# A change to a kernel

A Trainium2 kernel in Tile. Each change is traced through the code before it is run; then its result is given, and at the end why.

## The reference

~~~python
import math
import jax, jax.numpy as jnp
from jax import lax
import numpy as np
D_MODEL = 1024
BATCH = 1
SEQ = 512
DEPTH = 1
D_RNN = D_MODEL // 2
N_RNN_BLOCKS = 8
RNN_BLOCK = D_RNN // N_RNN_BLOCKS
CONV_WIDTH = 4
CONV_LEFT = 2
LRU_C = 8.0
N_ATTN_HEADS = 8
HEAD_DIM = 64
D_ATTN = N_ATTN_HEADS * HEAD_DIM
DILATED_PATTERNS = ((128, 1), (512, 4), (2048, 16))
Q_BLOCK = 128
N_BUCKETS = 32
MAX_DISTANCE = 1024
D_MIX = D_RNN + D_ATTN
D_IN = 2 * D_RNN + 3 * D_ATTN
D_FF = 4 * D_MODEL
EPS = 1e-6
NEG_INF = -1e30
kernel_name = "hybrid_rglru_dilated_attn_block"
def rms_norm(x, g):
    xf = x.astype(jnp.float32)
    y = xf * lax.rsqrt(jnp.mean(xf * xf, axis=-1, keepdims=True) + EPS)
    return (y * g.astype(jnp.float32)).astype(x.dtype)
def t5_bucket(rel):
    nb = N_BUCKETS // 2
    max_exact = nb // 2
    ret = jnp.where(rel > 0, nb, 0)
    n = jnp.abs(rel)
    nf = jnp.maximum(n, 1).astype(jnp.float32)
    large = max_exact + (jnp.log(nf / max_exact) / math.log(MAX_DISTANCE / max_exact)
                         * (nb - max_exact)).astype(jnp.int32)
    large = jnp.minimum(large, nb - 1)
    return ret + jnp.where(n < max_exact, n, large)
def centred_depthwise_conv(x, w, b):
    S = x.shape[1]
    xp = jnp.pad(x, ((0, 0), (CONV_LEFT, CONV_WIDTH - 1 - CONV_LEFT), (0, 0)))
    y = b
    for k in range(CONV_WIDTH):
        y = y + xp[:, k:k + S] * w[k]
    return y
def rg_lru(x, wa, ba, wx, bx, lam, reverse):
    B, S, _ = x.shape
    xb = x.reshape(B, S, N_RNN_BLOCKS, RNN_BLOCK)
    r = jax.nn.sigmoid((jnp.einsum('bsnc,ncd->bsnd', xb, wa).reshape(B, S, D_RNN) + ba).astype(jnp.float32))
    i = jax.nn.sigmoid((jnp.einsum('bsnc,ncd->bsnd', xb, wx).reshape(B, S, D_RNN) + bx).astype(jnp.float32))
    log_a = -LRU_C * jax.nn.softplus(-lam.astype(jnp.float32)) * r
    a = jnp.exp(log_a)
    b_in = jnp.sqrt(-jnp.expm1(2.0 * log_a)) * (i * x.astype(jnp.float32))
    def combine(c1, c2):
        a1, b1 = c1
        a2, b2 = c2
        return a1 * a2, a2 * b1 + b2
    _, h = lax.associative_scan(combine, (a, b_in), reverse=reverse, axis=1)
    return h
def dilated_attention(q, k, v, rel_bias):
    B, S, H, Dh = q.shape
    nb = S // Q_BLOCK
    scale = Dh ** -0.5
    pats = []
    for window, dil in DILATED_PATTERNS:
        half = window // (2 * dil)
        offs = jnp.arange(-half, half + 1, dtype=jnp.int32) * dil
        bias = rel_bias[t5_bucket(offs)].astype(jnp.float32).T
        pats.append((offs, bias))
    q_blocks = q.reshape(B, nb, Q_BLOCK, H, Dh).transpose(1, 0, 2, 3, 4)
    def one_block(args):
        qb, n = args
        pos = n * Q_BLOCK + jnp.arange(Q_BLOCK, dtype=jnp.int32)
        outs, lses = [], []
        for offs, bias in pats:
            kpos = pos[:, None] + offs[None, :]
            valid = (kpos >= 0) & (kpos < S)
            kidx = jnp.clip(kpos, 0, S - 1)
            kg = k[:, kidx]
            vg = v[:, kidx]
            logits = jnp.einsum('bqhd,bqjhd->bhqj', qb, kg).astype(jnp.float32) * scale
            logits = logits + bias[None, :, None, :]
            logits = jnp.where(valid[None, None], logits, NEG_INF)
            lse = jax.nn.logsumexp(logits, axis=-1)
            p = jnp.exp(logits - lse[..., None])
            outs.append(jnp.einsum('bhqj,bqjhd->bqhd', p.astype(v.dtype), vg).astype(jnp.float32))
            lses.append(lse)
        w = jax.nn.softmax(jnp.stack(lses, axis=0), axis=0)
        w = jnp.transpose(w, (0, 1, 3, 2))[..., None]
        o = jnp.sum(w * jnp.stack(outs, axis=0), axis=0)
        return o.astype(q.dtype)
    out = lax.map(one_block, (q_blocks, jnp.arange(nb, dtype=jnp.int32)))
    return out.transpose(1, 0, 2, 3, 4).reshape(B, S, H * Dh)
def setup_inputs(seed: int = 0) -> dict:
    key = jax.random.key(seed)
    ks = jax.random.split(key, 24)
    f32 = jnp.float32
    def nrm(k, shape, s):
        return jax.random.normal(k, shape, f32) * s
    def gain(k, shape):
        return 1.0 + 0.02 * jax.random.normal(k, shape, f32)
    def lam(k):
        u = jax.random.uniform(k, (DEPTH, D_RNN), f32, minval=0.9, maxval=0.999)
        s = u ** (1.0 / LRU_C)
        return jnp.log(s) - jnp.log1p(-s)
    return {
        "x": jax.random.normal(ks[0], (BATCH, SEQ, D_MODEL), f32),
        "attn_norm_g": gain(ks[1], (DEPTH, D_MODEL)),
        "w_in": nrm(ks[2], (DEPTH, D_MODEL, D_IN), D_MODEL ** -0.5),
        "conv_w": nrm(ks[3], (DEPTH, CONV_WIDTH, D_RNN), CONV_WIDTH ** -0.5),
        "conv_b": nrm(ks[4], (DEPTH, D_RNN), 0.01),
        "lru_wa_fwd": nrm(ks[5], (DEPTH, N_RNN_BLOCKS, RNN_BLOCK, RNN_BLOCK), RNN_BLOCK ** -0.5),
        "lru_ba_fwd": nrm(ks[6], (DEPTH, D_RNN), 0.01),
        "lru_wx_fwd": nrm(ks[7], (DEPTH, N_RNN_BLOCKS, RNN_BLOCK, RNN_BLOCK), RNN_BLOCK ** -0.5),
        "lru_bx_fwd": nrm(ks[8], (DEPTH, D_RNN), 0.01),
        "lru_lam_fwd": lam(ks[9]),
        "lru_wa_bwd": nrm(ks[10], (DEPTH, N_RNN_BLOCKS, RNN_BLOCK, RNN_BLOCK), RNN_BLOCK ** -0.5),
        "lru_ba_bwd": nrm(ks[11], (DEPTH, D_RNN), 0.01),
        "lru_wx_bwd": nrm(ks[12], (DEPTH, N_RNN_BLOCKS, RNN_BLOCK, RNN_BLOCK), RNN_BLOCK ** -0.5),
        "lru_bx_bwd": nrm(ks[13], (DEPTH, D_RNN), 0.01),
        "lru_lam_bwd": lam(ks[14]),
        "rel_bias": nrm(ks[15], (N_BUCKETS, N_ATTN_HEADS), 0.5),
        "norm_rnn_g": gain(ks[16], (DEPTH, D_RNN)),
        "norm_attn_g": gain(ks[17], (DEPTH, D_ATTN)),
        "w_out": nrm(ks[18], (DEPTH, D_MIX, D_MODEL), D_MIX ** -0.5),
        "mlp_norm_g": gain(ks[19], (DEPTH, D_MODEL)),
        "w_up": nrm(ks[20], (DEPTH, D_MODEL, D_FF), D_MODEL ** -0.5),
        "w_down": nrm(ks[21], (DEPTH, D_FF, D_MODEL), D_FF ** -0.5),
        "final_norm_g": gain(ks[22], (D_MODEL,)),
    }
def reference(x, attn_norm_g, w_in, conv_w, conv_b,
              lru_wa_fwd, lru_ba_fwd, lru_wx_fwd, lru_bx_fwd, lru_lam_fwd,
              lru_wa_bwd, lru_ba_bwd, lru_wx_bwd, lru_bx_bwd, lru_lam_bwd,
              rel_bias, norm_rnn_g, norm_attn_g, w_out,
              mlp_norm_g, w_up, w_down, final_norm_g):
    B, S, _ = x.shape
    for l in range(DEPTH):
        h = rms_norm(x, attn_norm_g[l])
        proj = h @ w_in[l]
        xr, gate, q, k, v = jnp.split(
            proj, [D_RNN, 2 * D_RNN, 2 * D_RNN + D_ATTN, 2 * D_RNN + 2 * D_ATTN], axis=-1)
        xr = centred_depthwise_conv(xr, conv_w[l], conv_b[l])
        h_f = rg_lru(xr, lru_wa_fwd[l], lru_ba_fwd[l], lru_wx_fwd[l], lru_bx_fwd[l], lru_lam_fwd[l], False)
        h_b = rg_lru(xr, lru_wa_bwd[l], lru_ba_bwd[l], lru_wx_bwd[l], lru_bx_bwd[l], lru_lam_bwd[l], True)
        y_rnn = (h_f + h_b).astype(x.dtype) * jax.nn.gelu(gate)
        qh = q.reshape(B, S, N_ATTN_HEADS, HEAD_DIM)
        kh = k.reshape(B, S, N_ATTN_HEADS, HEAD_DIM)
        vh = v.reshape(B, S, N_ATTN_HEADS, HEAD_DIM)
        y_attn = dilated_attention(qh, kh, vh, rel_bias)
        mix = jnp.concatenate([rms_norm(y_rnn, norm_rnn_g[l]), rms_norm(y_attn, norm_attn_g[l])], axis=-1)
        x = x + mix @ w_out[l]
        h = rms_norm(x, mlp_norm_g[l])
        x = x + jnp.square(jax.nn.relu(h @ w_up[l])) @ w_down[l]
    return rms_norm(x, final_norm_g)
_drawn_inputs = setup_inputs
def setup_inputs(seed=0):
    import zlib
    import numpy as np
    out = dict(_drawn_inputs(seed))
    spreads = {}
    factors = {'lru_ba_fwd': 41.056,
     'lru_bx_fwd': 31.713,
     'lru_ba_bwd': 41.651,
     'lru_bx_bwd': 30.773,
     'norm_rnn_g': 74.933,
     'norm_attn_g': 79.315,
     'mlp_norm_g': 14.172,
     'final_norm_g': 22.615}
    for name, (base, spread) in spreads.items():
        noise = np.random.default_rng([zlib.crc32(name.encode()), seed]).standard_normal(out[name].shape)
        drawn = base * np.exp(spread * noise) if base else spread * noise
        out[name] = __import__('jax').numpy.asarray(drawn.astype(out[name].dtype))
    for name, factor in factors.items():
        out[name] = (out[name] * factor).astype(out[name].dtype)
    return out
~~~

## The kernel

This version passes the check below. Parts that the changes do not touch are left out, as marked.

~~~python
import math
from collections import deque
from contextlib import ExitStack
import numpy as np
import concourse.bass as bass
import concourse.tile as tile
from concourse import mybir
from concourse._compat import with_exitstack
from concourse.masks import make_identity
FT = mybir.dt.float32
FR = mybir.dt.float32r
AF = mybir.ActivationFunctionType
OP = mybir.AluOpType
P = 128
S = 512
D = 1024
KD = D // P
NH = 8
DH = 64
NBUCK = 32
MAXD = 1024
PATTERNS = ((128, 1), (512, 4), (2048, 16))
EPS = 1e-6
LRU_C = 8.0
NEG = -1e30
DFF = 4096
NF = DFF // P
PRE = 4
GA = 4
SC = (24, 26, 28, 30, 32, 34, 40, 42, 48, 50, 56, 58)
HF = NF // 2
NQ = HF // 4
TH = S // 2
VEC = {}
_o = 0
for _n, _w in (("ag", 8), ("w0", 4), ("w1", 4), ("w2", 4), ("w3", 4), ("cb", 4),
               ("ba0", 4), ("bx0", 4), ("ba1", 4), ("bx1", 4), ("lam", 8),
# ... lines 38 to 40 left out
NVEC = _o
# ... lines 42 to 63 left out
def hybrid_kernel(ctx: ExitStack, tc, xw, xT, w_in, w_v, w_out, w_up, w_dn, gates, vecs, rel, onehot, fg, out):
    nc = tc.nc
    consts = ctx.enter_context(tc.tile_pool(name="consts", bufs=1))
    big = ctx.enter_context(tc.tile_pool(name="big", bufs=1))
    stream = ctx.enter_context(tc.tile_pool(name="stream", bufs=3))
    work = ctx.enter_context(tc.tile_pool(name="work", bufs=1))
    dram = ctx.enter_context(tc.tile_pool(name="dram", bufs=1, space=bass.MemoryType.DRAM))
    psum = ctx.enter_context(tc.tile_pool(name="psum", bufs=1, space=bass.MemoryType.PSUM))
    ctx.enter_context(tc.manual_schedule(engines={nc.tensor.engine, nc.scalar.engine, nc.vector.engine, nc.gpsimd.engine}))
    act = nc.scalar.activation
    stt = nc.vector.scalar_tensor_tensor
    NG = 48
    def g_(name, dt=FT, shape=(P, S)):
        return work.tile(list(shape), dt, name=name, tag="g", bufs=NG)
    def small(name, w):
        return work.tile([P, w], FT, name=name, tag="sm%d" % w, bufs=8)
    def ps_(name, tag):
        return psum.tile([P, S], FT, name=name, tag=tag, bufs={"pj": 4, "gs": 2, "et": 2}[tag])
    def f(t):
        return t.bitcast(FT)
    vt = consts.tile([P, NVEC], FT, name="vt")
    nc.scalar.dma_start(vt, vecs)
    def vec(n, i):
        return vt[:, VEC[n] + i:VEC[n] + i + 1]
    ones = consts.tile([P, P], FT, name="ones")
    nc.vector.memset(ones, 1.0)
    epsb = consts.tile([P, 1], FT, name="epsb")
    nc.vector.memset(epsb, EPS)
    ident = consts.tile([P, P], FT, name="ident")
    make_identity(nc, ident)
    mhalf = consts.tile([P, 4], FT, name="mhalf")
    nc.gpsimd.memset(mhalf, -0.5)
    warm = consts.tile([P, 1], FT, name="warm")
    act(warm, epsb, AF.Exp)
    pwarm = ps_("pwarm", "et")
    for _ in range(8):
        nc.tensor.matmul(pwarm[:, :P], lhsT=ones, rhs=ones, start=True, stop=True)
    def softplus_consts():
        ts, tt = nc.gpsimd.tensor_scalar, nc.gpsimd.tensor_tensor
        lam = vt[:, VEC["lam"]:VEC["lam"] + 8]
        e8, sp, z, z2, pl = [small(n, 8) for n in ("e8", "sp8", "z8", "z28", "pl8")]
        cneg = consts.tile([P, 8], FT, name="cneg")
        chalf = consts.tile([P, 8], FT, name="chalf")
        stt(e8, lam, -1.0, lam, op0=OP.mult, op1=OP.max)
        nc.vector.tensor_scalar(sp, lam, -1.0, 0.0, op0=OP.mult, op1=OP.max)
        yield
        act(e8, e8, AF.Exp, scale=-1.0)
# ... lines 111 to 122 left out
        ts(pl, pl, 2.0, None, op0=OP.mult)
        tt(sp, pl, sp, op=OP.add)
        ts(cneg, sp, -LRU_C, None, op0=OP.mult)
        ts(chalf, sp, 0.5 * LRU_C, None, op0=OP.mult)
        yield cneg, chalf
    spc = softplus_consts()
    next(spc)
    chunks = []
    chunks.extend([None] * 3)
    chunks.append(w_in[3])
    for kp in range(4):
        chunks.append(w_v[kp])
    for ct in range(4, 8):
        chunks.append(w_in[ct])
    for p in range(4):
        chunks.append(w_in[8 + p])
        chunks.append(w_in[12 + p])
    for h in range(2):
        for c in range(4):
            chunks.append(w_out[h, c])
    for h in range(2):
        for ff in range(HF):
            chunks.append(w_up[h * HF + ff])
        for a, b in (("11", "s1"), ("s2", "22"), ("s3", "21")):
            for q in range(NQ):
                chunks.extend([(h, a, q), (h, b, q)])
        chunks.extend([(h, "s4", q) for q in range(NQ)])
    C_V, C_G, C_QK, C_WO, C_UP = 4, 8, 12, 20, 28
    CH = HF + 7 * NQ
    raws, splits = {}, {}
    st = {"rc": 0}
    def wblock(h, b, q):
        return w_dn[h, int(b[1]) - 1, (int(b[0]) - 1) * NQ + q]
    plain = deque(i for i, c in enumerate(chunks) if c is not None and not (isinstance(c, tuple) and c[1][0] == "s"))
    def emit_dma():
        if plain:
            i = plain.popleft()
            r = stream.tile([P, 1024], FT, name="wraw", tag="wraw", bufs=3)
            nc.sync.dma_start(r, wblock(*chunks[i]) if isinstance(chunks[i], tuple) else chunks[i])
            raws[i] = r
    def conv_hi(i):
        if i < len(chunks):
            hi = stream.tile([P, 1024], FR, name="whi", tag="whi", bufs=4)
            act(hi, raws[i], AF.Copy)
            splits[i] = (hi,)
    def conv_lo(i):
        if i < len(chunks):
            r = raws.pop(i)
            lo = stream.tile([P, 1024], FR, name="wlo", tag="wlo", bufs=4)
            nc.vector.tensor_tensor(lo, r, f(splits[i][0]), op=OP.subtract)
            splits[i] += (lo,)
            c = chunks[i]
            if isinstance(c, tuple) and c[1][0] == "s":
                nxt = {"s1": ("s2", "22"), "s2": ("s4", "21")}.get(c[1])
                if nxt:
                    nc.gpsimd.dma_start(r, wblock(c[0], nxt[1], c[2]), accum_op=OP.add)
                    raws[C_UP + c[0] * CH + HF + {"s2": 2 * NQ + 2 * c[2], "s4": 6 * NQ + c[2]}[nxt[0]]] = r
            else:
                emit_dma()
    def feed(c, k):
        if k == 2:
            conv_hi(c + 3)
        elif k == 4:
            conv_lo(c + 3)
    def mm3(o, a, b, first, last):
        nc.tensor.matmul(o, lhsT=a[0], rhs=b[0], start=bool(first), stop=False)
        nc.tensor.matmul(o, lhsT=a[0], rhs=b[1], start=False, stop=False)
        nc.tensor.matmul(o, lhsT=a[1], rhs=b[0], start=False, stop=bool(last))
    gwr = {}
    def gate_load(t):
        gwr[t] = g_("gwr")
        nc.sync.dma_start(gwr[t], gates[t])
    h_hi = big.tile([P, KD, S], FR, name="h_hi", tag="bigA")
    h_lo = big.tile([P, KD, S], FR, name="h_lo", tag="bigB")
    XW = S + 3 * P
    xwt, w3 = [], []
    for k in range(KD):
        if 4 <= k < 7:
            xwt.append(stream.tile([P, 1024], FT, name="wraw", tag="wraw", bufs=3)[:, :XW])
        else:
            xwt.append(work.tile([P, 1024], FT, name="tw", tag="tw", bufs=4)[:, :XW])
        if k == 0:
            nc.sync.dma_start(xwt[0][:, :S], xw[0][:, :S])
            nc.sync.dma_start(xwt[0][:, S:], xw[0][:, S:])
        else:
            nc.sync.dma_start(xwt[k], xw[k])
    sqx = {}
    def cvx(k):
        x, w = xwt[k][:, :S], xwt[k][:, S:]
        act(h_hi[:, k, :], x, AF.Copy, scale=vec("ag", k))
        hi, lo = g_("w3h", FR), g_("w3l", FR)
        if k == 0:
            nc.vector.tensor_copy(hi[:, :3 * P], w)
        else:
            act(hi[:, :3 * P], w, AF.Copy)
        stt(h_lo[:, k, :], x, vec("ag", k), f(h_hi)[:, k, :], op0=OP.mult, op1=OP.subtract)
        nc.vector.tensor_tensor(lo[:, :3 * P], w, f(hi)[:, :3 * P], op=OP.subtract)
        w3.append((hi, lo))
    def sq(k):
        sqx[k] = g_("sqx")
        act(sqx[k], xwt[k][:, :S], AF.Square)
    def addsq(k):
        nc.vector.tensor_tensor(sqx[0], sqx[0], sqx.pop(k), op=OP.add)
    cvx(0)
    next(spc)
# ... lines 228 to 240 left out
    def hk(k):
        return (h_hi[:, k, :], h_lo[:, k, :])
    def wk(c, k):
        if c < 3:
            return tuple(t[:, c * P:(c + 1) * P] for t in w3[k])
        hi, lo = splits[c]
        return (hi[:, k * P:(k + 1) * P], lo[:, k * P:(k + 1) * P])
    def fan(t, c, n, w):
        base = t[:, c:c + 1]
        return bass.AP(tensor=base.tensor, offset=base.offset, ap=[base.ap[0]] + ([[1, n]] if n > 1 else []) + [[0, w]])
    def rows_of(cols, tag):
        pr = ps_("prow", tag)
        for tt in range(4):
            nc.tensor.transpose(pr[:, tt * P:(tt + 1) * P], cols(tt), ident)
        return pr
    def rstd_cols(ssc, n):
        v = small("rv", 4)
        nc.vector.tensor_scalar(v, ssc, 1.0 / n, EPS, op0=OP.mult, op1=OP.add)
        r = consts.tile([P, 4], FT, name="rcol_%d" % st["rc"])
        st["rc"] += 1
        nc.gpsimd.tensor_tensor(r, v, mhalf, op=OP.pow)
        return r
    def row_tile(cols, tag):
        pr = rows_of(lambda tt: fan(cols, tt, 1, P), tag)
        r = g_("rrow")
        act(r, pr, AF.Copy)
        return r
    def col_sums(ss, tag):
        pc = ps_("pcs", tag)
        for tt in range(4):
            nc.tensor.matmul(pc[:, tt:tt + 1], lhsT=ss[:, tt * P:(tt + 1) * P], rhs=ones[:, 0:1], start=True, stop=True)
        return pc[:, 0:4]
    pxr = {t: ps_("pxr", "pj") for t in range(3)}
    for k in range(KD):
        if k == KD - 1:
            rcol = rstd_cols(col_sums(sqx[0], "et"), D)
        if k == 0:
            for i, (a, b) in enumerate(((0, 0), (0, 1), (1, 0))):
                for t in range(3):
                    nc.tensor.matmul(pxr[t], lhsT=wk(t, 0)[a], rhs=hk(0)[b], start=i == 0, stop=False)
            continue
        for t in range(3):
            mm3(pxr[t], wk(t, k), hk(k), False, k == KD - 1)
    relt = consts.tile([NBUCK + 1, NH], FT, name="relt")
    nc.scalar.dma_start(relt, rel)
    oht = [work.tile([NBUCK + 1, S], FT, name="oht", tag="g", bufs=NG) for _ in range(2)]
    for i in range(2):
        nc.scalar.dma_start(oht[i], onehot[:, i * S:(i + 1) * S])
    nbd = dram.tile([NH, 2 * S], FT, name="nbd")
    def bias_prep():
        for i in range(2):
            pbz = ps_("pbias", "pj")
            nc.tensor.matmul(pbz[0:NH, :], lhsT=relt, rhs=oht[i], start=True, stop=True)
            nbs = g_("nbs", shape=(NH, S))
            nc.vector.tensor_scalar(nbs, pbz[0:NH, :], -1.0, None, op0=OP.mult)
            nc.scalar.dma_start(nbd[:, i * S:(i + 1) * S], nbs)
    tws = {}
    def load_tw(h):
        t = work.tile([P, 1024], FT, name="tw", tag="tw", bufs=4)[:, :896]
        ap = bass.AP(tensor=nbd.tensor, offset=nbd.offset + h * 2 * S, ap=[[1, P], [1, 896]])
        nc.sync.dma_start(t, ap)
        tws[h] = t
    xc, xch, xcl, gt = {}, {}, {}, {}
    gwt, gact = {}, {}
    def gate_weights(t):
        raw = gwr.pop(t)
        hi, lo = g_("gwh", FR), g_("gwl", FR)
        act(hi, raw, AF.Copy)
        nc.gpsimd.tensor_tensor(lo, raw, f(hi), op=OP.subtract)
        gwt[t] = (hi, lo)
    xrt = {}
    def conv_a(t, pp):
        xr = g_("xr")
        nc.vector.tensor_tensor(xr, pp, rstd, op=OP.mult)
        c = g_("xc")
        act(c, xr, AF.Identity, scale=vec("w2", t), bias=vec("cb", t))
        xrt[t], xc[t] = xr, c
    def conv_b(t):
        xr, c = xrt.pop(t), xc[t]
        stt(c[:, 2:], xr[:, :S - 2], vec("w0", t), c[:, 2:], op0=OP.mult, op1=OP.add)
        stt(c[:, 1:], xr[:, :S - 1], vec("w1", t), c[:, 1:], op0=OP.mult, op1=OP.add)
        stt(c[:, :S - 1], xr[:, 1:], vec("w3", t), c[:, :S - 1], op0=OP.mult, op1=OP.add)
    def conv_h(t):
        xch[t] = g_("xch", FR)
        act(xch[t], xc[t], AF.Copy)
    def conv_c(t):
        xcl[t] = g_("xcl", FR)
        nc.vector.tensor_tensor(xcl[t], xc[t], f(xch[t]), op=OP.subtract)
    def lru_gate(t, m):
        hi, lo = gwt[t]
        pg = ps_("pg", "pj")
        sl = slice(m * P, (m + 1) * P)
        mm3(pg, (hi[:, sl], lo[:, sl]), (xch[t], xcl[t]), True, True)
        o = g_("ga")
        act(o, pg, AF.Sigmoid, bias=vec(("ba0", "bx0", "ba1", "bx1")[m], t))
        gact[t, m] = o
    def lru_x(t):
        for m in (1, 3):
            o = gact[t, m]
            nc.vector.tensor_tensor(o, o, xc[t], op=OP.mult)
        del gwt[t], xc[t], xch[t], xcl[t]
    lru_a, lru_t = {}, {}
    def lru_exp(t):
        for d in range(2):
            r = gact[t, 2 * d]
            a = g_("la")
            act(a, r, AF.Exp, scale=cneg[:, d * 4 + t:d * 4 + t + 1])
            act(r, r, AF.Tanh, scale=chalf[:, d * 4 + t:d * 4 + t + 1])
            lru_a[t, d] = a
    def lru_sqrt(t):
        for d in range(2):
            act(gact[t, 2 * d], gact[t, 2 * d], AF.Sqrt)
    def lru_gelu(t):
        act(gt[t], gt[t], AF.Gelu_apprx_tanh)
    def scan_ops(t):
        hs = []
        def one(d):
            def pre():
                r, ix, a = gact[t, 2 * d], gact.pop((t, 2 * d + 1)), lru_a[t, d]
                stt(r, a, 1.0, r, op0=OP.add, op1=OP.mult)
                nc.vector.tensor_tensor(ix, ix, r, op=OP.mult)
                hs.append(ix)
            def run():
                r, ix, a = gact.pop((t, 2 * d)), hs.pop(), lru_a.pop((t, d))
                if d == 0:
                    nc.vector.tensor_tensor_scan(r, a, ix, 0.0, op0=OP.mult, op1=OP.add)
                else:
                    nc.vector.tensor_tensor_scan(r[:, ::-1], a[:, ::-1], ix[:, ::-1], 0.0, op0=OP.mult, op1=OP.add)
                hs.append(r)
            return [pre, run]
        ops = one(0)
        p1, r1 = one(1)
        def pre1():
            keep = hs.pop()
            p1()
            hs.append(keep)
            hs[0], hs[1] = hs[1], hs[0]
        def keep_hs():
            r1()
            scanned[t] = hs
        return ops + [pre1, keep_hs]
    scanned = {}
    def scan_ops_end(t):
        def both():
            hs, g = scanned.pop(t), gt.pop(t)
            nc.vector.tensor_tensor(hs[0], hs[0], hs[1], op=OP.add)
            nc.vector.tensor_tensor(g, g, hs[0], op=OP.mult)
            yrnn[t] = g
        return both
    ycat = {}
    ssy = {}
    pend = {}
    def y_sq(y, half):
        pend[half] = g_("ysq")
        act(pend[half], y, AF.Square)
    def y_add(half):
        q = pend.pop(half)
        if half in ssy:
            nc.vector.tensor_tensor(ssy[half], ssy[half], q, op=OP.add)
        else:
            ssy[half] = q
    def y_hi(k, y):
        ycat[k] = (g_("yh", FR), g_("yl", FR))
        act(ycat[k][0], y, AF.Copy, scale=vec("yg", k))
    def y_lo(k, y):
        hi, lo = ycat[k]
        stt(lo, y, vec("yg", k), f(hi), op0=OP.mult, op1=OP.subtract)
    yrnn = {}
    rr = {}
    rc = {}
    def rnn_cols():
        rc[0] = rstd_cols(col_sums(ssy[0], "et"), S)
    def rnn_rows():
        rr[0] = row_tile(rc[0], "et")
    def rnn_scaled(*ts):
        for t in ts:
            nc.vector.tensor_tensor(yrnn[t], yrnn[t], rr[0], op=OP.mult)
    def rnn_split(*ts):
        for t in ts:
            y_hi(t, yrnn[t])
        for t in ts:
            y_lo(t, yrnn.pop(t))
    def proj_thunks(c, tag, done):
        o = {}
        def mk(k):
            def run():
                if k == 0:
                    o["p"] = ps_("pp", tag)
                mm3(o["p"], wk(c, k), hk(k), k == 0, k == KD - 1)
                feed(c, k)
                if k == KD - 1:
                    done(o["p"])
            return run
        return [mk(k) for k in range(KD)]
    def gate_evac(t, p):
        g = g_("gt")
        nc.vector.tensor_tensor(g, p, rstd, op=OP.mult)
        gt[t] = g
    def weave(main, sub, first, step):
        for n, th in enumerate(main):
            th()
            if sub and n >= first and (n - first) % step == 0:
                sub.popleft()()
    pxr[3] = ps_("pxr", "pj")
    def xmm(ks):
        for k in ks:
            mm3(pxr[3], wk(3, k), hk(k), k == 0, k == KD - 1)
    for i in (3, 4, 5):
        conv_hi(i)
    for i in (3, 4, 5):
        conv_lo(i)
    for t in range(4):
        gate_weights(t)
    cneg, chalf = next(spc)
    xmm((0,))
    rstd = row_tile(rcol, "et")
    conv_a(0, pxr[0])
    conv_a(1, pxr[1])
    xmm((1, 2, 3, 4))
    conv_b(0)
    conv_h(0)
    conv_a(2, pxr[2])
    xmm((5, 6))
    conv_c(0)
    conv_b(1)
    conv_h(1)
    xmm((7,))
    conv_a(3, pxr[3])
    conv_c(1)
    scans = deque()
    def lru_hooks(n):
        m = n - GA
        if m in (11, 12, 14, 15):
            lru_x({11: 0, 12: 1, 14: 2, 15: 3}[m])
        if m in (12, 13, 20, 22):
            lru_exp({12: 0, 13: 1, 20: 2, 22: 3}[m])
        if m in (16, 17, 27, 28):
            t = {16: 0, 17: 1, 27: 2, 28: 3}[m]
            lru_sqrt(t)
            scans.extend(scan_ops(t)[:4])
        if n in SC:
            scans.popleft()()
    pv = {}
    vtag = {0: "et", 2: "gs", 3: "gs", 1: "et"}
    steps = [(k, tt) for k in range(KD) for tt in (0, 2, 3, 1)]
    for n, (k, tt) in enumerate(steps):
        c = C_V + k // 2
        if k == 0:
            pv[tt] = ps_("pv", vtag[tt])
        hi, lo = splits[c]
        sl = slice((k % 2) * S, (k % 2 + 1) * S)
        tsl = slice(tt * P, (tt + 1) * P)
        mm3(pv[tt], (h_hi[:, k, tsl], h_lo[:, k, tsl]), (hi[:, sl], lo[:, sl]), k == 0, k == KD - 1)
        if n >= 16:
            feed(c, n % 8)
        if n in (8, 11, 14):
            conv_hi({8: 6, 11: 7, 14: 8}[n])
        if n in (9, 12, 15):
            conv_lo({9: 6, 12: 7, 15: 8}[n])
        if n >= GA and n < GA + 12 and (n - GA) % 3:
            t, m = (n - GA) // 3, 2 * ((n - GA) % 3 - 1)
            lru_gate(t, m)
            lru_gate(t, m + 1)
        if n == 0:
            conv_b(2)
            conv_h(2)
        if n == 2:
            conv_b(3)
            conv_c(2)
        if n == GA + 1:
            conv_h(3)
            conv_c(3)
        lru_hooks(n)
        if n == 18:
            bias_prep()
            load_tw(0)
            load_tw(1)
    vs = big.tile([P, 4, S], FT, name="vs", tag="bigC")
    last = [scan_ops_end(t) for t in range(4)]
    def gate_done(t):
        def run(p):
            gate_evac(t, p)
        return run
    gsteps = [th for t in range(4) for th in proj_thunks(C_G + t, "pj", gate_done(t))]
    for n, th in enumerate(gsteps):
        th()
        lru_hooks(32 + n)
        if n in (7, 9, 15, 17):
            tt = {7: 0, 9: 2, 15: 3, 17: 1}[n]
            act(vs[:, tt, :], pv[tt], AF.Copy, scale=rcol[:, tt:tt + 1])
        if n >= 8 and n % 8 == 3:
            lru_gelu(n // 8 - 1)
    qs, ks = {}, {}
    def q_evac(p, pp):
        t = g_("qraw")
        stt(t[:, ::-1], pp, -(DH ** -0.5), rstd, op0=OP.mult, op1=OP.mult)
        qs[p] = t
    def k_evac(p, pp):
        t = g_("kraw")
        nc.vector.tensor_tensor(t, pp, rstd, op=OP.mult)
        ks[p] = t
    et, en, zs = {}, {}, {}
    psq = {}
    def att_s(p, qt):
        c0 = P * qt
        psq[p] = [ps_("ps", "gs") for _ in range(2)]
        for e in range(2):
            r = slice(64 * e, 64 * e + 64)
            nc.tensor.matmul(psq[p][e], lhsT=qs[p][r, c0:c0 + P], rhs=ks[p][r, :], start=True, stop=True)
    def att_e(p, qt):
        if qt == 0:
            en[2 * p], en[2 * p + 1] = [], []
            zs[p] = small("zz", 8)
        pss = psq.pop(p)
        c0 = P * qt
        for e in range(2):
            h = 2 * p + e
            t = g_("e")
            mn = small("mn", 1)
            nc.vector.tensor_tensor_reduce(t, pss[e], tws[h][:, c0:c0 + S], 1.0, 3.0e38, OP.add, OP.min, mn)
            act(t, t, AF.Exp, scale=-1.0, bias=mn, accum_out=zs[p][:, 2 * qt + e:2 * qt + e + 1])
            en[h].append(t)
        if qt == 3:
            del qs[p], ks[p], tws[2 * p], tws[2 * p + 1]
    def att_t(h, jt):
        pt = ps_("pt", "et")
        for qt in range(4):
            nc.tensor.transpose(pt[:, qt * P:(qt + 1) * P], en[h][qt][:, jt * P:(jt + 1) * P], ident)
        t = g_("ett")
        act(t, pt, AF.Copy)
        et[h, jt] = t
        if jt == 3:
            del en[h]
    pav, zrow, rzbs = {}, {}, {}
    def att_z(p):
        rz = small("rz", 8)
        nc.vector.reciprocal(rz, zs.pop(p))
        rzb = g_("rzb")
        nc.vector.tensor_copy(rzb, fan(rz, 0, 8, DH))
        rzbs[p] = rzb
    def att_r(p):
        rzb = rzbs.pop(p)
        pr = rows_of(lambda tt: rzb[:, tt * P:(tt + 1) * P], "et")
        zrow[p] = g_("zrow")
        act(zrow[p], pr, AF.Copy)
    def att_av(p, jts):
        if 0 in jts:
            pav[p] = ps_("pav", "pj")
        for jt in jts:
            for e in range(2):
                a = slice(64 * e, 64 * e + 64)
                h = 2 * p + e
                nc.tensor.matmul(pav[p][a, :], lhsT=vs[:, jt, h * DH:(h + 1) * DH], rhs=et.pop((h, jt)),
                                 start=jt == 0, stop=jt == 3)
        if 3 in jts:
            y = g_("yp")
            nc.vector.tensor_tensor(y[:, ::-1], pav.pop(p), zrow.pop(p), op=OP.mult)
            y_sq(y, 1)
            y_hi(4 + p, y)
            y_lo(4 + p, y)
            y_add(1)
    def q_thunks(p, is_k, tag="pj"):
        c = C_QK + 2 * p + is_k
        o = {}
        def mk(k):
            def run():
                if k == 0:
                    o["p"] = ps_("pqk", tag)
                mm3(o["p"], wk(c, k), hk(k), k == 0, k == KD - 1)
                feed(c, k)
                if k == KD - 1:
                    (k_evac if is_k else q_evac)(p, o["p"])
            return run
        return [mk(k) for k in range(KD)]
    x1 = {}
    def wok(c, j, k):
        hi, lo = splits[c]
        sl = slice((j * 4 + k) * P, (j * 4 + k + 1) * P)
        return hi[:, sl], lo[:, sl]
    def wo_thunks(half, c2):
        c = C_WO + half * 4 + c2
        o = {}
        def mk(j, k):
            def run():
                if k == 0:
                    o["p"] = ps_("pwo", "pj")
                mm3(o["p"], wok(c, j, k), ycat[half * 4 + k], k == 0, k == 3)
                feed(c, 4 * j + k)
                if k == 3:
                    cc = 2 * c2 + j
                    nc.vector.tensor_tensor(x1[cc], x1[cc], o["p"], op=OP.add)
            return run
        return [mk(j, k) for j in range(2) for k in range(4)]
    for n, th in enumerate(q_thunks(0, 0) + q_thunks(0, 1)):
        th()
        if n == 3:
            lru_gelu(3)
        if n in (1, 5):
            scans.popleft()()
    fillers = deque()
    def fill(n):
        for _ in range(n):
            if fillers and fillers[0] is None:
                fillers.popleft()
                load_x()
            if fillers:
                fillers.popleft()()
    for p in range(1, 4):
        fillers.extend(q_thunks(p, 0) + q_thunks(p, 1))
    fillers.append(None)
    for c2 in range(4):
        fillers.extend(wo_thunks(0, c2))
    def load_x():
        xb = big.tile([P, KD, S], FT, name="x1", tag="bigA")
        for cc in range(KD):
            x1[cc] = xb[:, cc, :]
            nc.sync.dma_start(x1[cc], xT[cc])
    def rnn_end(t):
        last[t]()
    def rnn_sq(t):
        y_sq(yrnn[t], 0)
    for n in range(PRE):
        fill(1)
        if n in (0, 2):
            scans.popleft()()
    assert not scans
    early = {(0, 2): [lambda: rnn_sq(0)],
             (0, 3): [lambda: y_add(0), lambda: rnn_sq(1)],
             (1, 0): [lambda: y_add(0), lambda: rnn_sq(2)],
             (1, 1): [lambda: y_add(0), lambda: rnn_sq(3)],
             (1, 2): [lambda: y_add(0)]}
    late = {(0, 0): [lambda: rnn_end(0)], (0, 1): [lambda: rnn_end(1)],
            (0, 2): [lambda: rnn_end(2)], (0, 3): [lambda: rnn_end(3)],
            (1, 2): [rnn_cols], (1, 3): [rnn_rows, lambda: rnn_scaled(0, 1)],
            (2, 0): [lambda: rnn_split(0, 1), lambda: rnn_scaled(2, 3)],
            (2, 1): [lambda: rnn_split(2, 3)]}
    for i in range(5):
        for u in range(4):
            if i < 4:
                att_s(i, u)
                if u == 0 and i < 3:
                    load_tw(2 * i + 2)
                if u == 2 and i < 3:
                    load_tw(2 * i + 3)
            if i >= 1:
                att_t(2 * i - 2, u)
                att_t(2 * i - 1, u)
            if i < 4:
                att_e(i, u)
            if u == 2 and i >= 1:
                att_av(i - 1, (0, 1))
            if u == 0 and i >= 2:
                att_av(i - 2, (2, 3))
            if u == 0 and i >= 1:
                att_z(i - 1)
            for e in early.pop((i, u), ()):
                e()
            fill(2)
            if u == 1 and i >= 1:
                att_r(i - 1)
            fill(2)
            for e in late.pop((i, u), ()):
                e()
    fill(8)
    assert not fillers and not scans
    h2h = big.tile([P, KD, S], FR, name="h2h", tag="bigB")
    h2l = big.tile([P, KD, S], FR, name="h2l", tag="bigC")
    pw = {}
    tags = ["gs", "gs", "pj", "pj", "pj", "pj", "et", "et"]
    def wo_b(cc, k):
        c = C_WO + 4 + cc // 2
        if k == 0:
            pw[cc] = ps_("pwo", tags[cc])
        mm3(pw[cc], wok(c, cc % 2, k), ycat[4 + k], k == 0, k == 3)
    def wo_x(cc):
        t = g_("wot")
        nc.vector.tensor_tensor(t, pw[cc], rr[1], op=OP.mult)
        nc.vector.tensor_tensor(x1[cc], x1[cc], t, op=OP.add)
        act(h2h[:, cc, :], x1[cc], AF.Copy, scale=vec("mg", cc))
    def wo_l(cc):
        stt(h2l[:, cc, :], x1[cc], vec("mg", cc), f(h2h)[:, cc, :], op0=OP.mult, op1=OP.subtract)
    c = C_WO + 4
    wo_b(0, 0)
    wo_b(0, 1)
    conv_hi(c + 3)
    att_av(3, (2, 3))
    wo_b(0, 2)
    for k in range(3):
        wo_b(1, k)
    wo_b(2, 0)
    conv_lo(c + 3)
    cs = col_sums(ssy[1], "et")
    rc1 = rstd_cols(cs, S)
    wo_b(2, 1)
    wo_b(2, 2)
    wo_b(0, 3)
    wo_b(1, 3)
    rr[1] = row_tile(rc1, "et")
    conv_hi(c + 4)
    wo_b(2, 3)
    wo_x(0)
    wo_x(1)
    conv_lo(c + 4)
    wo_l(0)
    for k in range(4):
        wo_b(3, k)
    wo_x(2)
    wo_l(1)
    conv_hi(c + 5)
    wo_x(3)
    wo_l(2)
    for k in range(4):
        wo_b(4, k)
    conv_lo(c + 5)
    wo_x(4)
    wo_l(3)
    for k in range(4):
        wo_b(5, k)
    conv_hi(c + 6)
    wo_x(5)
    conv_lo(c + 6)
    wo_l(4)
    for k in range(4):
# ... lines 764 to 776 left out
    def x1_transpose(tt, n):
        pt = ps_("pxt", "gs")
        for j in range(4):
            nc.tensor.transpose(pt[:, j * P:(j + 1) * P], x1[4 * n + j][:, tt * P:(tt + 1) * P], ident)
        t = g_("x1n")
        act(t, pt, AF.Copy)
        x1n[tt, n] = t
        s = small("ssn", 1)
# ... lines 785 to 787 left out
        if n == 1:
            r = consts.tile([P, 1], FT, name="r2_%d" % tt)
# ... lines 790 to 794 left out
    def h2k(k):
        return (h2h[:, k, :], h2l[:, k, :])
    def up_evac(ff, p):
# ... lines 798 to 801 left out
        if ff >= HF // 2:
            k = ff - HF // 2
            q, c = k // 2, slice((k % 2) * TH, (k % 2 + 1) * TH)
            if k % 2 == 0:
                for n in ("s1", "s2", "s3", "22"):
# ... lines 807 to 809 left out
            e, s2, s3, s4 = [opa[n, q][:, c] for n in ("s1", "s2", "s3", "22")]
            nc.vector.tensor_tensor(e, a22, a21, op=OP.subtract)
            stt(s2, a11, -1.0, e, op0=OP.mult, op1=OP.subtract)
            nc.vector.tensor_tensor(s3, a11, a21, op=OP.subtract)
            stt(s4, s2, -1.0, a12, op0=OP.mult, op1=OP.subtract)
    def a_parts(w, q):
        if w in ("s1", "s2", "s3", "22"):
            return [(slice(0, S), opa[w, q])]
        t, cs = {"11": (0, slice(0, TH)), "21": (HF // 2, slice(0, TH)), "s4": (HF // 2, slice(TH, S))}[w]
        return [(slice(j * TH, (j + 1) * TH), raw_a[t + 2 * q + j][:, cs]) for j in range(2)]
    def a_hi(w, q):
        if w == "s1":
            t = work.tile([P, 1024], FR, name="tw", tag="tw", bufs=4)
            hi, lo = t[:, :S], t[:, S:]
        else:
            hi, lo = g_("ah", FR), g_("al", FR)
        for c, src in a_parts(w, q):
            act(hi[:, c], src, AF.Copy)
        opsplit[w, q] = (hi, lo)
    def a_lo(w, q):
        hi, lo = opsplit[w, q]
        for c, src in a_parts(w, q):
            nc.vector.tensor_tensor(lo[:, c], src, f(hi)[:, c], op=OP.subtract)
        if w in ("s1", "s2", "s3", "22"):
            del opa[w, q]
        else:
            for j in range(2):
                if w == "11":
                    raw_a.pop(2 * q + j)
                elif w == "s4":
                    raw_a.pop(HF // 2 + 2 * q + j)
    sso, xf = {}, {}
    def fin_half(tt, n):
        s = small("sso", 1)
        scr = g_("scr")
        act(scr, x1n[tt, n], AF.Square, accum_out=s)
        sso[tt, n] = s
    def fin(tt):
        r = small("rf", 1)
        nc.vector.tensor_tensor(r, sso[tt, 0], sso[tt, 1], op=OP.add)
        act(r, r, AF.Sqrt, scale=1.0 / D, bias=epsb)
        nc.vector.reciprocal(r, r)
        o = g_("ot")
        act(o, xf[tt], AF.Copy, scale=r)
        nc.scalar.dma_start(out[tt * P:(tt + 1) * P, S:], o)
        o = g_("ot")
        stt(o, x1n[tt, 0], r, fgt[0], op0=OP.mult, op1=OP.mult)
        nc.sync.dma_start(out[tt * P:(tt + 1) * P, 0:S], o)
    def fin_other(tt):
        fin_half(tt, 1)
        xf[tt] = g_("xf")
        nc.vector.tensor_tensor(xf[tt], x1n[tt, 1], fgt[1], op=OP.mult)
    def load_s1(half, ts):
        for q in range(NQ):
            t = ts[:, q, :]
            nc.sync.dma_start(t, wblock(half, "11", q))
            nc.gpsimd.dma_start(t, wblock(half, "12", q), accum_op=OP.add)
            raws[C_UP + half * CH + HF + 2 * q + 1] = t
    def load_s3(half, q):
        t = work.tile([P, 1024], FT, name="tw", tag="tw", bufs=4)
        nc.sync.dma_start(t, wblock(half, "12", q))
        nc.gpsimd.dma_start(t, wblock(half, "22", q), accum_op=OP.add)
        raws[C_UP + half * CH + HF + 4 * NQ + 2 * q] = t
    ts = None
    nr2 = {}
    for half in range(2):
        c0 = C_UP + half * CH
# ... lines 877 to 895 left out
        for ff in range(start, HF):
# ... lines 897 to 909 left out
            if ff == 11 - 8 * half:
                if half == 0:
                    ts = big.tile([P, NQ, 1024], FT, name="ts", tag="bigA")
                    for tt in range(4):
                        nr2[tt] = consts.tile([P, 1], FT, name="nr2_%d" % tt)
                        nc.vector.tensor_scalar(nr2[tt], r2[tt], -1.0, None, op0=OP.mult)
                load_s1(half, ts)
        def add(src, i, tt, n):
            g = 2 * i + tt
            stt(x1n[g, n], src, (nr2 if n == 1 else r2)[g], x1n[g, n], op0=OP.mult, op1=OP.add)
# ... lines 920 to 945 left out
        def dmm(j, dst, tt, k2):
            _, w, q = seq[j]
            hi, lo = splits[cd + j]
            sl = slice(k2 * S, (k2 + 1) * S)
            ah, al = opsplit[w, q]
            tsl = slice(k2 * TH + tt * P, k2 * TH + (tt + 1) * P)
            mm3(dst[tt], (ah[:, tsl], al[:, tsl]), (hi[:, sl], lo[:, sl]), q == 0 and k2 == 0, q == NQ - 1 and k2 == 1)
        def dfeed(j, m):
            if m == 0:
                conv_hi(cd + j + 3)
            elif m == 1:
                conv_lo(cd + j + 3)
            elif m == 2 and todo:
                a_hi(*todo[0])
            elif m == 3 and todo:
                a_lo(*todo.popleft())
# ... lines 962 to 1006 left out
def kernel(**inputs):
# ... lines 1008 to 1012 left out
    def cols(v):
        return v.reshape(-1, P).T
# ... lines 1015 to 1043 left out
    feed, args = {}, []
    for n, arr in arrs.items():
        feed["in_%s_dram" % n] = arr
        args.append(nc.dram_tensor("in_%s_dram" % n, arr.shape, mybir.dt.from_np(arr.dtype),
                                   kind="ExternalInput").ap())
    args.append(nc.dram_tensor("out_0_dram", (S, D), FT, kind="ExternalOutput").ap())
# ... lines 1050 to 1054 left out
~~~

## The check

Each version is built for the chip and then run in the instruction-level simulator with its race detector on. The run must end, and the outputs must be finite and agree with the reference within bounds. A version can fail by a data race, a semaphore race, a deadlock, NaN or inf, wrong values, a read of memory that it has not written, or a refusal by the build. The simulator fills memory that was never written with NaN and refuses most reads of bytes that still belong to an earlier tile. Tile gives a tile its slot at its first write; tiles of one tag take their slots in the order in which the code first writes them, while other ready work may be reordered; a deadlock over slots is found when the kernel is built.

## Change 1, to the kernel above

~~~diff
--- before.py
+++ after.py
@@ -25,7 +25,7 @@
 NEG = -1e30
 DFF = 4096
 NF = DFF // P
-PRE = 4
+PRE = 6
 GA = 4
 SC = (24, 26, 28, 30, 32, 34, 40, 42, 48, 50, 56, 58)
 HF = NF // 2
@@ -135,8 +135,8 @@
     for ct in range(4, 8):
         chunks.append(w_in[ct])
     for p in range(4):
+        chunks.append(w_in[12 + p])
         chunks.append(w_in[8 + p])
-        chunks.append(w_in[12 + p])
     for h in range(2):
         for c in range(4):
             chunks.append(w_out[h, c])
@@ -183,6 +183,11 @@
         if k == 2:
             conv_hi(c + 3)
         elif k == 4:
+            conv_lo(c + 3)
+    def feed_q(c, k):
+        if k == 1:
+            conv_hi(c + 3)
+        elif k == 5:
             conv_lo(c + 3)
     def mm3(o, a, b, first, last):
         nc.tensor.matmul(o, lhsT=a[0], rhs=b[0], start=bool(first), stop=False)
@@ -445,21 +450,24 @@
     def xmm(ks):
         for k in ks:
             mm3(pxr[3], wk(3, k), hk(k), k == 0, k == KD - 1)
-    for i in (3, 4, 5):
-        conv_hi(i)
-    for i in (3, 4, 5):
-        conv_lo(i)
-    for t in range(4):
-        gate_weights(t)
+    conv_hi(3)
+    conv_lo(3)
+    gate_weights(0)
+    conv_hi(4)
+    gate_weights(1)
     cneg, chalf = next(spc)
     xmm((0,))
     rstd = row_tile(rcol, "et")
     conv_a(0, pxr[0])
     conv_a(1, pxr[1])
+    gate_weights(2)
+    conv_lo(4)
     xmm((1, 2, 3, 4))
     conv_b(0)
     conv_h(0)
     conv_a(2, pxr[2])
+    gate_weights(3)
+    conv_hi(5)
     xmm((5, 6))
     conv_c(0)
     conv_b(1)
@@ -502,12 +510,14 @@
             lru_gate(t, m)
             lru_gate(t, m + 1)
         if n == 0:
+            conv_lo(5)
             conv_b(2)
-            conv_h(2)
         if n == 2:
             conv_b(3)
+        if n == GA + 1:
+            conv_h(2)
             conv_c(2)
-        if n == GA + 1:
+        if n == GA + 2:
             conv_h(3)
             conv_c(3)
         lru_hooks(n)
@@ -530,23 +540,44 @@
             act(vs[:, tt, :], pv[tt], AF.Copy, scale=rcol[:, tt:tt + 1])
         if n >= 8 and n % 8 == 3:
             lru_gelu(n // 8 - 1)
-    qs, ks = {}, {}
+    raw, sp = {}, {}
+    halves = (slice(0, 64), slice(64, 128))
     def q_evac(p, pp):
-        t = g_("qraw")
+        t = raw[p, 0] = g_("qraw")
         stt(t[:, ::-1], pp, -(DH ** -0.5), rstd, op0=OP.mult, op1=OP.mult)
-        qs[p] = t
     def k_evac(p, pp):
-        t = g_("kraw")
+        t = raw[p, 1] = g_("kraw")
         nc.vector.tensor_tensor(t, pp, rstd, op=OP.mult)
-        ks[p] = t
+    def s_hi(p, is_k, e):
+        t = sp[p, is_k, "h", e] = g_("kh" if is_k else "qs", FR)
+        own, other = halves[e], halves[1 - e]
+        act(t[own], raw[p, is_k][own], AF.Copy)
+        if is_k:
+            nc.sync.dma_start(f(t)[other], f(t)[own])
+    def s_lo(p, is_k, e):
+        hi = sp[p, is_k, "h", e]
+        own, other = halves[e], halves[1 - e]
+        if is_k:
+            t = sp[p, 1, "l", e] = g_("kl", FR)
+            nc.vector.tensor_tensor(t[own], raw[p, 1][own], f(hi)[own], op=OP.subtract)
+            nc.sync.dma_start(f(t)[other], f(t)[own])
+        else:
+            nc.vector.tensor_tensor(hi[other], raw[p, 0][own], f(hi)[own], op=OP.subtract)
+        if e == 1:
+            del raw[p, is_k]
     et, en, zs = {}, {}, {}
     psq = {}
     def att_s(p, qt):
         c0 = P * qt
         psq[p] = [ps_("ps", "gs") for _ in range(2)]
         for e in range(2):
-            r = slice(64 * e, 64 * e + 64)
-            nc.tensor.matmul(psq[p][e], lhsT=qs[p][r, c0:c0 + P], rhs=ks[p][r, :], start=True, stop=True)
+            if p == 0:
+                r = halves[e]
+                nc.tensor.matmul(psq[p][e], lhsT=raw[p, 0][r, c0:c0 + P], rhs=raw[p, 1][r, :], start=True, stop=True)
+            else:
+                q = sp[p, 0, "h", e][:, c0:c0 + P]
+                nc.tensor.matmul(psq[p][e], lhsT=q, rhs=sp[p, 1, "h", e], start=True, stop=False)
+                nc.tensor.matmul(psq[p][e], lhsT=q, rhs=sp[p, 1, "l", e], start=False, stop=True)
     def att_e(p, qt):
         if qt == 0:
             en[2 * p], en[2 * p + 1] = [], []
@@ -561,7 +592,12 @@
             act(t, t, AF.Exp, scale=-1.0, bias=mn, accum_out=zs[p][:, 2 * qt + e:2 * qt + e + 1])
             en[h].append(t)
         if qt == 3:
-            del qs[p], ks[p], tws[2 * p], tws[2 * p + 1]
+            if p:
+                for e in range(2):
+                    del sp[p, 0, "h", e], sp[p, 1, "h", e], sp[p, 1, "l", e]
+            else:
+                del raw[0, 0], raw[0, 1]
+            del tws[2 * p], tws[2 * p + 1]
     def att_t(h, jt):
         pt = ps_("pt", "et")
         for qt in range(4):
@@ -571,7 +607,7 @@
         et[h, jt] = t
         if jt == 3:
             del en[h]
-    pav, zrow, rzbs = {}, {}, {}
+    pav, zrow, rzbs, y_rest = {}, {}, {}, {}
     def att_z(p):
         rz = small("rz", 8)
         nc.vector.reciprocal(rz, zs.pop(p))
@@ -583,6 +619,9 @@
         pr = rows_of(lambda tt: rzb[:, tt * P:(tt + 1) * P], "et")
         zrow[p] = g_("zrow")
         act(zrow[p], pr, AF.Copy)
+    def att_y(p):
+        y_lo(4 + p, y_rest.pop(p))
+        y_add(1)
     def att_av(p, jts):
         if 0 in jts:
             pav[p] = ps_("pav", "pj")
@@ -597,17 +636,16 @@
             nc.vector.tensor_tensor(y[:, ::-1], pav.pop(p), zrow.pop(p), op=OP.mult)
             y_sq(y, 1)
             y_hi(4 + p, y)
-            y_lo(4 + p, y)
-            y_add(1)
+            y_rest[p] = y
     def q_thunks(p, is_k, tag="pj"):
-        c = C_QK + 2 * p + is_k
+        c = C_QK + 2 * p + 1 - is_k
         o = {}
         def mk(k):
             def run():
                 if k == 0:
                     o["p"] = ps_("pqk", tag)
                 mm3(o["p"], wk(c, k), hk(k), k == 0, k == KD - 1)
-                feed(c, k)
+                feed_q(c, k)
                 if k == KD - 1:
                     (k_evac if is_k else q_evac)(p, o["p"])
             return run
@@ -625,13 +663,13 @@
                 if k == 0:
                     o["p"] = ps_("pwo", "pj")
                 mm3(o["p"], wok(c, j, k), ycat[half * 4 + k], k == 0, k == 3)
-                feed(c, 4 * j + k)
+                feed_q(c, 4 * j + k)
                 if k == 3:
                     cc = 2 * c2 + j
                     nc.vector.tensor_tensor(x1[cc], x1[cc], o["p"], op=OP.add)
             return run
         return [mk(j, k) for j in range(2) for k in range(4)]
-    for n, th in enumerate(q_thunks(0, 0) + q_thunks(0, 1)):
+    for n, th in enumerate(q_thunks(0, 1) + q_thunks(0, 0)):
         th()
         if n == 3:
             lru_gelu(3)
@@ -646,7 +684,7 @@
             if fillers:
                 fillers.popleft()()
     for p in range(1, 4):
-        fillers.extend(q_thunks(p, 0) + q_thunks(p, 1))
+        fillers.extend(q_thunks(p, 1) + q_thunks(p, 0))
     fillers.append(None)
     for c2 in range(4):
         fillers.extend(wo_thunks(0, c2))
@@ -659,21 +697,39 @@
         last[t]()
     def rnn_sq(t):
         y_sq(yrnn[t], 0)
+    def scaled(t):
+        return lambda: rnn_scaled(t)
+    def hi(t):
+        return lambda: y_hi(t, yrnn[t])
+    def lo(t):
+        return lambda: y_lo(t, yrnn.pop(t))
+    def end(t):
+        return lambda: rnn_end(t)
+    def sq_(t):
+        return lambda: rnn_sq(t)
+    def add():
+        y_add(0)
+    plan = {(0, 0, 2): [sq_(0)], (0, 0, 3): [end(1)],
+            (0, 1, 1): [sq_(1)],
+            (0, 2, 3): [add],
+            (1, 0, 2): [end(2)], (1, 0, 4): [sq_(2)],
+            (1, 1, 0): [add], (1, 1, 2): [end(3)], (1, 1, 4): [sq_(3)],
+            (1, 2, 0): [add], (1, 2, 2): [rnn_cols], (1, 3, 1): [rnn_rows],
+            (1, 3, 3): [scaled(0)], (1, 3, 4): [scaled(1), hi(0), hi(1)],
+            (2, 1, 2): [lo(0), lo(1)], (2, 1, 3): [scaled(2), scaled(3), hi(2), hi(3)], (2, 2, 2): [lo(2), lo(3)]}
+    for i in range(3):
+        for key, (is_k, fn, e) in {(0, 2): (1, s_hi, 0), (0, 3): (1, s_hi, 1), (1, 0): (1, s_lo, 0), (1, 1): (1, s_lo, 1),
+                                   (2, 2): (0, s_hi, 0), (2, 3): (0, s_hi, 1), (3, 0): (0, s_lo, 0), (3, 1): (0, s_lo, 1)}.items():
+            plan.setdefault((i,) + key, []).append(lambda fn=fn, a=(i + 1, is_k, e): fn(*a))
+    def beside(*key):
+        for e in plan.pop(key, ()):
+            e()
     for n in range(PRE):
         fill(1)
         if n in (0, 2):
             scans.popleft()()
     assert not scans
-    early = {(0, 2): [lambda: rnn_sq(0)],
-             (0, 3): [lambda: y_add(0), lambda: rnn_sq(1)],
-             (1, 0): [lambda: y_add(0), lambda: rnn_sq(2)],
-             (1, 1): [lambda: y_add(0), lambda: rnn_sq(3)],
-             (1, 2): [lambda: y_add(0)]}
-    late = {(0, 0): [lambda: rnn_end(0)], (0, 1): [lambda: rnn_end(1)],
-            (0, 2): [lambda: rnn_end(2)], (0, 3): [lambda: rnn_end(3)],
-            (1, 2): [rnn_cols], (1, 3): [rnn_rows, lambda: rnn_scaled(0, 1)],
-            (2, 0): [lambda: rnn_split(0, 1), lambda: rnn_scaled(2, 3)],
-            (2, 1): [lambda: rnn_split(2, 3)]}
+    rnn_end(0)
     for i in range(5):
         for u in range(4):
             if i < 4:
@@ -689,20 +745,25 @@
                 att_e(i, u)
             if u == 2 and i >= 1:
                 att_av(i - 1, (0, 1))
+            if u == 0 and i >= 1:
+                att_z(i - 1)
             if u == 0 and i >= 2:
                 att_av(i - 2, (2, 3))
-            if u == 0 and i >= 1:
-                att_z(i - 1)
-            for e in early.pop((i, u), ()):
-                e()
-            fill(2)
+            beside(i, u, 0)
+            fill(1)
+            beside(i, u, 1)
+            fill(1)
             if u == 1 and i >= 1:
                 att_r(i - 1)
-            fill(2)
-            for e in late.pop((i, u), ()):
-                e()
+            if u == 0 and i >= 2:
+                att_y(i - 2)
+            beside(i, u, 2)
+            fill(1)
+            beside(i, u, 3)
+            fill(1)
+            beside(i, u, 4)
     fill(8)
-    assert not fillers and not scans
+    assert not fillers and not plan
     h2h = big.tile([P, KD, S], FR, name="h2h", tag="bigB")
     h2l = big.tile([P, KD, S], FR, name="h2l", tag="bigC")
     pw = {}
@@ -724,6 +785,7 @@
     wo_b(0, 1)
     conv_hi(c + 3)
     att_av(3, (2, 3))
+    att_y(3)
     wo_b(0, 2)
     for k in range(3):
         wo_b(1, k)
~~~

### Trace

1. The hunks, in order.
 - `PRE` 4→6: six filler thunks run before the attention loop.
 - `chunks`: for each p the key weights `w_in[12 + p]` now precede `w_in[8 + p]`.
 - `feed_q`: conversion at k = 1 and 5 (tags `whi`, `wlo`, `wraw`).
 - Prologue: `conv_hi/lo` of chunks 3 to 5 and `gate_weights` are spread out; `conv_h/conv_c` of 2 and 3 move later (tag `g`).
 - `raw`, `sp`, `s_hi`, `s_lo`, `att_s`, `att_e`: for p ≥ 1 the scores use split operands in FR; there are new DMAs inside one SBUF tile.
 - `att_y`, `y_rest`: `y_lo` and `y_add(1)` leave `att_av`.
 - `q_thunks`, `wo_thunks`: new chunk index, `feed_q`.
 - `plan`/`beside` replace `early`/`late`; `rnn_end(0)` moves before the loop; `att_z` precedes `att_av`; fills are taken singly.
 - `att_y(3)` is called in the tail.

2. Chunk order. With k first, `c = C_QK + 2 * p + 1 - is_k` gives 12 for (0, k) and 13 for (0, q), and `chunks` holds `w_in[12]` at 12 and `w_in[8]` at 13. For p = 3 the pair is 18, 19. Call order `q_thunks(p, 1) + q_thunks(p, 0)` walks 12, 13, … in sequence, so weights and evacuations agree.

3. Does `feed_q` take a slot too early? At k = 1 of chunk c, `conv_hi(c + 3)` writes the fourth `whi` slot after c, c+1, c+2, which chunk c−1 held. All eight thunks of c−1 were issued before chunk c started, so ScalarE waits on matmuls already queued. `conv_lo` at k = 5 follows its `conv_hi`, and `raws[c + 3]` was loaded by the `emit_dma()` inside `conv_lo(c)`. The handover from `feed` also joins: chunk 11 fed 14, and chunk 12 feeds 15.

4. The prologue. `xmm` reads chunk 3 only, converted first. The loop's n = 0 reads chunk 4, and `conv_lo(4)` stands before `xmm((1, 2, 3, 4))`. Chunk 5 is first used at k = 2, n = 8; `conv_lo(5)` is at n = 0. `conv_hi(8)` at n = 14 needs the load that `conv_lo(5)` emits, issued fourteen steps earlier. `lru_gate(2, …)` first runs at n = 11, with `conv_h(2)` at n = 5; `lru_gate(3, …)` runs at n = 14, with `conv_h(3)` at n = 6 after `conv_b(3)` at n = 2. `softplus_consts` is partly left out, but its `next(spc)` stays before the first use of `cneg`. All four `gate_weights` precede n = 5.

5. Filler timing against `plan`. Fills done at (i, u, pos) number 6 + 4(4i + u) + (0, 1, 2, 3, 4). At (0, 0, 2) that is 8, so `k_evac(1)` has just run and `s_hi(1, 1, 0)` finds `raw[1, 1]`. At (0, 2, 2) it is 16, so `q_evac(1)` has run. The middle trip gives 24 and 32, the last 40 and 48. `att_s(p, 0)` comes at the start of trip p, after `s_lo(p, 0, 1)` at (p−1, 3, 1). Every operand exists under its key before it is read. `del raw[p, is_k]` happens only at e = 1 of `s_lo`, the last reader.

6. Are the split operands right and legal? For e = 0, `act(t[own], …)` writes rows 0–63 of q, and `nc.vector.tensor_tensor(hi[other], raw[p, 0][own], f(hi)[own], …)` puts the remainder in rows 64–127. Its two SBUF inputs start in the same quadrant, so the hang condition that the Trainium skill gives under VectorE for inputs in different quadrants is not met. The key tile has own rows duplicated by `nc.sync.dma_start(f(t)[other], f(t)[own])`, with equal dtype and disjoint partitions. The 128-row contraction gives (q_hi + q_lo)·k_hi, then the second matmul adds (q_hi + q_lo)·k_lo with `start=False`. Both write one `gs` tile consecutively, so `start=True` on the first clears the bits, and the second adds, as the PSUM page of the Trainium skill describes. All 128 rows of each tile are written, and the `::-1` in `q_evac` covers all columns.

7. Space in tag `g` (48 slots). A heavy place is (2, 2) before `att_av`: about 20 exponent and transposed tiles, 6 in `sp` for p = 2, 4 for p = 3's keys, 6 in `ycat[0..3]`, 2 in `yrnn`, 2 in `ycat[4]`, and about 3 others: about 43. The partial listing does not allow an exact total; no cycle shows in the printed order.

8. `att_y`. For p = 0, `att_av(0, (2, 3))` runs at (2, 0) and sets `pend[1]`; `att_y(0)` follows in the same u before another `y_sq(…, 1)`. p = 1 and 2 repeat this at (3, 0) and (4, 0); p = 3 is paired in the tail before `col_sums(ssy[1], "et")`. Four squares, four additions.

9. Does half 0 keep the same pairing? `y_sq` does `pend[half] = g_("ysq")`, a single entry per half, and `y_add` pops it. The old lists had `y_add(0)` at (0, 3), (1, 0), (1, 1), (1, 2): four. The new plan runs:
 - (0, 0, 2) `sq_(0)`: `pend[0]` = square of `yrnn[0]`.
 - (0, 0, 3) `end(1)`.
 - (0, 1, 1) `sq_(1)`: `pend[0]` is reassigned to the square of `yrnn[1]`.
 - (0, 2, 3) `add`: pops the square of `yrnn[1]`; `ssy[0]` becomes that tile.
 - (1, 0, 4) `sq_(2)`, (1, 1, 0) `add`.
 - (1, 1, 4) `sq_(3)`, (1, 2, 0) `add`.
 - (1, 2, 2) `rnn_cols`.
 No `add` lies between `sq_(0)` and `sq_(1)`.

10. Could another entry supply it? The `setdefault` loop appends only `s_hi` and `s_lo`. `beside` pops each key once, and no other printed line calls `y_add(0)`. Only three additions run, so the square of `yrnn[0]` is dropped, and no Python error arises because each pop finds an entry. The orphan tile is written and never read, which leaves its values finite and breaks no ordering.

11. Size of the effect. `rstd_cols(col_sums(ssy[0], "et"), S)` still divides by 512 channels while summing 384. With channel groups of similar energy, the mean square is about 3/4 of the true one, and `rr[0]` is about 1.15 times too large. `rnn_scaled` applies it to all four `yrnn` tiles, whose gains carry the 74.933 factor. That half of `mix` enters `w_out` beside the correctly scaled attention half, so the final norm cannot cancel it.

12. Remaining places. `assert not plan` holds: every key has i ≤ 2, u ≤ 3, pos ≤ 4, and is visited. Fillers hold 48 + `None` + 32 entries; 6 + 80 fills exhaust them. The first output thunk is fill 49, after `lo(2), lo(3)` at (2, 2, 2), so `ycat[0..3]` is complete. The local names `hi`, `lo`, `add` are bound before `plan` captures them.

13. Weighing. The lost addition is certain on every schedule, and nothing printed shows an earlier build refusal, race or deadlock. The least certain other points are the FR tiles filled through an FT view and the slot total. The forecast is finite outputs that miss the reference through the RNN branch's normalisation.

Verdict before the run: it gives wrong values (chance of passing: 3 in 100).

### Result

The version gave wrong values.

~~~text
output 0 (1, 512, 1024): relative error 9.067e-02 (under 2e-2 is asked for); farthest at (0, 23, 930): -30.87925148010254 for -4.683901786804199
~~~

## Trying a fix

Step 9 found this fault. Output 0's relative error of 9.067e-02, with (0, 23, 930) farthest, fits `rr[0]` built without the square of `yrnn[0]`. The repair must supply `add` before `sq_(1)` overwrites `pend[0]`; the entry that overwrites it is the nearest place.

~~~diff
--- before.py
+++ after.py
@@ -711,5 +711,5 @@
         y_add(0)
     plan = {(0, 0, 2): [sq_(0)], (0, 0, 3): [end(1)],
-            (0, 1, 1): [sq_(1)],
+            (0, 1, 1): [add, sq_(1)],
             (0, 2, 3): [add],
             (1, 0, 2): [end(2)], (1, 0, 4): [sq_(2)],
~~~

Four squares now meet four additions before `rnn_cols`. The first `add` only stores the tile in `ssy[0]` and issues no instruction. The square of `yrnn[0]` stays live until the addition at (0, 2, 3), so one more slot of tag `g` is held there, away from the crowded second and third trips. A precision slip in the split scores could have hidden behind this error, but the operands traced correctly, so a pass is likely. Chance of passing: 91 in 100.

The patched version passed the check.

The pass confirms that the lost square was the fault and that nothing behind it fails this check; the patched version was not run on a chip. The patch cures the fault and keeps every part of the change. It costs one more slot of tag `g` only until the addition at (0, 2, 3). The tile of the square of `yrnn[0]` stays in use beyond that, as `ssy[0]`, until `rnn_cols`, but there the unpatched version holds a tile as `ssy[0]` too. The try's "four additions" are four `y_add(0)` calls, of which three add. `add` could equally stand at any place after `sq_(0)` and before `sq_(1)`. No run tested the other hunks alone.

## Why change 1 failed

The rule comes from the code itself: `pend` has one entry per half, so each `y_sq` must be followed by its `y_add` before the next `y_sq` of that half. The removed `early` list protected the old version: each `rnn_sq` was followed by `y_add(0)` before the next one. A chip would be harmed too, since the built program simply lacks the term (not run).

The trace in hindsight. The forecast was right, and by the true cause. Step 9 decided it with "No `add` lies between `sq_(0)` and `sq_(1)`".

Two counts are false. Step 10's "Only three additions run" is three `y_add(0)` calls: the first assigns `ssy[half] = q`, so two additions run. Step 8's "Four squares, four additions" is four `y_add(1)` calls, with three additions.

The slot total of step 7 and the equal channel energy behind 1.15 in step 11 are estimates; step 4 touches the left-out `softplus_consts`. The patched version keeps the FR tiles and frees no slot earlier, so this check does not object to either.

To carry over. When a schedule table is rewritten around a one-entry holder such as `pend[half]`, list the fills and takes in run order and check that every fill is taken before the next; popping without an error does not show that all terms arrived.
